# A change to a kernel

A Trainium2 kernel in Tile. Each change is traced through the code before it is run; then its result is given, and at the end why.

## The inputs

From the reference program:

~~~python
D_MODEL = 2048
BATCH = 1
SEQ = 256
DEPTH = 1
N_MIXERS = 3
N_HEADS = 16
HEAD_DIM = D_MODEL // N_HEADS
D_FF = 4 * D_MODEL
CONV_WIDTH = 31
MOBA_BLOCK = 256
MOBA_TOPK = 3
MOBA_Q_CHUNK = 16
FOX_Q_BLOCK = 128
NORM_EPS = 1e-6
NEG_INF = -1e30
LAYER_MIXERS = tuple(i % N_MIXERS for i in range(DEPTH))
N_CONV = LAYER_MIXERS.count(0)
N_MOBA = LAYER_MIXERS.count(1)
N_FOX = LAYER_MIXERS.count(2)
kernel_name = 'hybrid_conv_moba_fox_decoder'
_drawn_inputs = setup_inputs
def setup_inputs(seed: int = 0) -> dict:
    key = jax.random.key(seed)
    ks = iter(jax.random.split(key, 32))
    d = D_MODEL
    sd = d ** -0.5
    return {
        'x': _normal(next(ks), (BATCH, SEQ, d), 1.0),
        'c': _normal(next(ks), (BATCH, d), 1.0),
        'norm1_g': 1.0 + _normal(next(ks), (DEPTH, d), 0.02),
        'norm2_g': 1.0 + _normal(next(ks), (DEPTH, d), 0.02),
        'mod_w': _normal(next(ks), (DEPTH, d, 6 * d), 0.5 * sd),
        'mod_b': _normal(next(ks), (DEPTH, 6 * d), 0.02),
        'mlp_w1': _normal(next(ks), (DEPTH, d, D_FF), sd),
        'mlp_w2': _normal(next(ks), (DEPTH, D_FF, d), D_FF ** -0.5),
        'conv_w_in': _normal(next(ks), (N_CONV, d, 2 * d), sd),
        'conv_b_in': _normal(next(ks), (N_CONV, 2 * d), 0.02),
        'conv_dw_w': _normal(next(ks), (N_CONV, CONV_WIDTH, d), CONV_WIDTH ** -0.5),
        'conv_dw_b': _normal(next(ks), (N_CONV, d), 0.02),
        'conv_ln_g': 1.0 + _normal(next(ks), (N_CONV, d), 0.02),
        'conv_ln_b': _normal(next(ks), (N_CONV, d), 0.02),
        'conv_w_out': _normal(next(ks), (N_CONV, d, d), sd),
        'conv_b_out': _normal(next(ks), (N_CONV, d), 0.02),
        'moba_w_qkv': _normal(next(ks), (N_MOBA, d, 3 * d), sd),
        'moba_q_g': 1.0 + _normal(next(ks), (N_MOBA, HEAD_DIM), 0.02),
        'moba_k_g': 1.0 + _normal(next(ks), (N_MOBA, HEAD_DIM), 0.02),
        'moba_w_o': _normal(next(ks), (N_MOBA, d, d), sd),
        'fox_w_in': _normal(next(ks), (N_FOX, d, 4 * d + N_HEADS), sd),
        'fox_b_f': 2.0 + _normal(next(ks), (N_FOX, N_HEADS), 0.5),
        'fox_q_g': 1.0 + _normal(next(ks), (N_FOX, HEAD_DIM), 0.02),
        'fox_k_g': 1.0 + _normal(next(ks), (N_FOX, HEAD_DIM), 0.02),
        'fox_w_o': _normal(next(ks), (N_FOX, d, d), sd),
    }
def setup_inputs(seed=0):
    import zlib
    import numpy as np
    out = dict(_drawn_inputs(seed))
    spreads = {}
    factors = {'norm1_g': 4.607,
     'norm2_g': 3.335,
     'conv_b_in': 4.783,
     'conv_ln_g': 4.246,
     'conv_ln_b': 4.767,
     'conv_b_out': 2.942,
     'conv_dw_b': 7.004}
    for name, (base, spread) in spreads.items():
        noise = np.random.default_rng([zlib.crc32(name.encode()), seed]).standard_normal(out[name].shape)
        drawn = base * np.exp(spread * noise) if base else spread * noise
        out[name] = jnp.asarray(drawn.astype(out[name].dtype))
    for name, factor in factors.items():
        out[name] = (out[name] * factor).astype(out[name].dtype)
    return out
~~~

## The kernel

This version passes the check below. Parts that the changes do not touch are left out, as marked.

~~~python
from contextlib import ExitStack
from itertools import chain
import concourse.bass as bass
import concourse.tile as tile
from concourse import mybir
from concourse._compat import with_exitstack
F32 = mybir.dt.float32
F32R = mybir.dt.float32r
AF = mybir.ActivationFunctionType
ALU = mybir.AluOpType
PSUM = bass.MemoryType.PSUM
P = 128
T = 256
D = 2048
KT = D // P
# ... lines 16 to 24 left out
    ("dwb", KT), ("lng", KT), ("lnb", KT), ("b_out", KT), ("dww", KT * TAPS), ("ident", P), ("fold", 2 * P), ("same", 32),
):
    VEC[_name] = _at
    _at += _n
NVEC = _at
SH1, SC1, G1, SH2, SC2, G2 = range(6)
GROUPS = [[4 * w + b for b in range(4)] for w in (G1, SC2)]
ROWS = [nb for g in GROUPS for nb in g]
# ... lines 33 to 50 stand in the diff
ROOM = 6
COLS_IN = 3
HI_ON_DVE = (2, 5)
COLS_FIRST = 1
# ... lines 55 to 67 stand in the diff
GATES = [(2, 3)] + [(0, 2)] * 6
CHUNKS = 8
AHEAD = 5
NATIVE_AT_FIRST = [("U", 0), ("U", 1), ("B", 0)]
SUM_BY_DMA = ("U", 0)
SLOTS = [(0, name) for name in "PRCAQB"] + [(1, "P"), (0, "U")] + [(1, name) for name in "RCAQBU"]
SUMS = {"R": "C", "Q": "A", "U": "B"}
PLACES = [[(5, (0, 0, 0)), (14, (0, 0, 1)), (21, (0, 1)), (28, (0, 2))]]
# ... lines 76 to 79 left out
def conv_block(ctx: ExitStack, tc: tile.TileContext, x, vec, dwq, c_row, mod_r, mod_c, w_first, w_in, w_out, w1, w2, out):
    nc = tc.nc
    const = ctx.enter_context(tc.tile_pool(name="const", bufs=1))
    wts = ctx.enter_context(tc.tile_pool(name="wts", bufs=1))
    acts = ctx.enter_context(tc.tile_pool(name="acts", bufs=1))
    scratch = ctx.enter_context(tc.tile_pool(name="scratch", bufs=1, space=bass.MemoryType.DRAM))
    tmp = ctx.enter_context(tc.tile_pool(name="tmp", bufs=2))
    ps = ctx.enter_context(tc.tile_pool(name="ps", bufs=2, space=PSUM))
# ... lines 88 to 91 left out
    nc.scalar.dma_start(v, vec[:, 0:soon])
    early_scope = tc.tile_pool(name="early", bufs=1)
    early = early_scope.__enter__()
    v2 = early.tile([P, NVEC - soon], F32, name="v2")
    dwq_sb = early.tile([P, 32 * len(PE_TILES)], F32, name="dwq_sb")
    def col(name, j=0, n=1):
        at = VEC[name] + j
        return v[:, at : at + n] if at < soon else v2[:, at - soon : at - soon + n]
    ubufs = [early.tile([P, PAD + T + 1], F32, name=f"u{i}") for i in range(EARLY_U)]
# ... lines 101 to 117 left out
    for i in range(2):
        p = ps.tile([P, 2, 2 * T], F32, name="mm", bufs=2)
# ... lines 120 to 125 left out
    state = {"used": 0}
    modc = const.tile([P, 6 * KT], F32, name="modc")
    nc.gpsimd.memset(modc, 0.0)
    for w in (SC1, G1, SC2, G2):
        nc.vector.tensor_scalar(col("modb", w * KT, KT), col("modb", w * KT, KT), 1.0, None, op0=ALU.add)
# ... lines 131 to 135 left out
    table(AF.Abs_reciprocal_sqrt, cond[:, KT - 1, 0:1])
    def urgent():
        return tc.high_priority(offset=URGENT)
    HALF = KT // 2
    raw = {}
    parts = {}
    unsplit = {}
# ... lines 143 to 150 stand in the diff
    def source(key):
        kind = key[0]
        if kind == "mod":
            return mod_r[ROWS.index(key[1]), key[2]]
        if kind == "col":
# ... lines 156 to 163 stand in the diff
            return w1[key[1], key[2], key[3]]
        if kind == "down":
            return w2[key[1], key[2], key[3]]
# ... lines 167 to 174 stand in the diff
            tag = home(key)
            waiting[tag] += 1
            if tag == "raw":
# ... lines 178 to 190 stand in the diff
                raw[key] = v2
                with tc.issue_after(state["load"].ins):
                    state["load"] = nc.sync.dma_start(dwq_sb, dwq)
            with tc.issue_after(state["load"].ins) if "load" in state else ExitStack():
                if tag == "hl":
# ... lines 196 to 201 stand in the diff
                        state["load"] = nc.sync.dma_start(raw[key][:, HALF:], source(key)[:, HALF:])
                else:
                    state["load"] = nc.sync.dma_start(raw[key], source(key))
    def take(key):
        assert order[state["used"]] == key, (order[state["used"]], key)
        state["used"] += 1
# ... lines 208 to 214 stand in the diff
        halves = parts.setdefault(key, [])
        for h in only:
            ks = slice(h * HALF, (h + 1) * HALF)
            hi = wts.tile([P, HALF, P], F32R, name="hi", bufs=6)
            lo = wts.tile([P, HALF, P], F32R, name="lo", bufs=6)
            with tc.issue_after(state["silu"]) if key == ("out", 1, 1) else tc.issue_after(state["hi_end"]) if key == ("up", 0, 1, 0) else tc.issue_after(state["guessed"]) if key == ("up", 0, 1, 1) else tc.issue_after(state["act_copied"]) if key == ("out", 1, 0) else tc.issue_after(state["scaled"] if key[2] == 0 else state["hi_end"]) if key[0] == "out" and key[1] > 1 else ExitStack():
                state["w_hi"] = nc.scalar.activation(hi, w[:, ks, :], AF.Copy).ins
            by = nc.vector if (key, h) in ON_DVE else engine
            if key == ("up", 0, 0, 1):
                lows_due.append((lo, w[:, ks, :], hi))
                halves.append((hi, lo))
                continue
            with tc.issue_after(state["e_end"]) if key[0] == "out" and engine is nc.vector else ExitStack():
                end = by.tensor_tensor(lo, w[:, ks, :], hi.bitcast(F32), op=ALU.subtract)
            if by is nc.gpsimd:
                state["pool"] = end.ins
            halves.append((hi, lo))
    def split_act(dst, src, on_act=True):
        if on_act:
            state["hi_end"] = nc.scalar.activation(dst[:, :, 0:T], src, AF.Copy).ins
        else:
            nc.vector.tensor_copy(dst[:, :, 0:T], src)
        state["lo_end"] = nc.vector.tensor_tensor(dst[:, :, T : 2 * T], src, dst[:, :, 0:T].bitcast(F32), op=ALU.subtract).ins
    def mm(p, c, key, acts_of, ks=range(KT), merged=False):
        halves = parts[key]
        for k in ks:
            hi, lo = halves[k // HALF]
            m = acts_of[k // 2][:, k % 2, :]
            if merged:
                out_p, begin, end = p[:, c, 0:T], k == 0, k == KT - 1
                w = hi[:, k % HALF, :]
                nc.tensor.matmul(out_p, w, m[:, 0:T], start=begin, stop=False)
                nc.tensor.matmul(out_p, w, m[:, T : 2 * T], start=False, stop=False)
                state["mm_end"] = nc.tensor.matmul(out_p, lo[:, k % HALF, :], m[:, 0:T], start=False, stop=end)
                continue
            nc.tensor.matmul(p[:, c, :], hi[:, k % HALF, :], m, start=(k == 0), stop=(k == KT - 1))
            state["mm_end"] = nc.tensor.matmul(
# ... lines 252 to 257 stand in the diff
        for k in range(KT):
            hi, lo = halves[k // HALF]
            high, low = highs[k // ROOM][:, k % ROOM, begin : SHIFTS + T], lows[k // HALF][:, k % HALF, :]
            all_p, main_p = p[:, c, begin : SHIFTS + T], p[:, c, SHIFTS : SHIFTS + T]
            w = hi[:, k % HALF, :]
            nc.tensor.matmul(all_p, w, high, start=k == 0, stop=False, skip_group_check=True)
            nc.tensor.matmul(main_p, w, low, start=False, stop=False, skip_group_check=True)
            state["mm_end"] = nc.tensor.matmul(
                all_p, lo[:, k % HALF, :], high, start=False, stop=k == KT - 1, skip_group_check=True
            )
            yield
    def mm_tokens(p, job):
        for k in range(HALF):
            hi, lo = [w[:, 4 * (k % 2) : 4 * (k % 2) + 4, :].rearrange("p k n -> p (k n)")
                      for w in parts[job + (k // 4,)][k // 2 % 2]]
            at = HALF * (job[2] % 2) + k
            m = hl[at // 2][:, at % 2, :]
            for t in range(2):
                three(p[:, t, :], [m[:, n : n + P] for n in (t * P, T + t * P)], (hi, lo), at == 0, at == KT - 1)
    def three(p, x_parts, w_parts, begin, end, grouped=True):
        (x_hi, x_lo), (w_hi, w_lo) = x_parts, w_parts
        nc.tensor.matmul(p, x_hi, w_hi, start=begin, stop=False, skip_group_check=not grouped)
        nc.tensor.matmul(p, x_hi, w_lo, start=False, stop=False, skip_group_check=not grouped)
        state["three_end"] = nc.tensor.matmul(p, x_lo, w_hi, start=False, stop=end, skip_group_check=not grouped)
    def turn(k2):
        b = two()
# ... lines 284 to 286 left out
    def ordered(engine, op):
        with tc.issue_after(last_on[engine]) if engine in last_on else ExitStack():
            last_on[engine] = op().ins
# ... lines 290 to 299 left out
    def load_blocks(w, flat, by):
        engine = nc.scalar if by == "act" else nc.gpsimd
        ordered(by, lambda: engine.dma_start(w.rearrange("p (a m) -> p a m", a=4), flat.rearrange("a i g m -> (i g) a m")))
# ... lines 303 to 305 left out
    def views(dst, t, w):
        hi, lo = [dst[:, :, n : n + P].rearrange("p k (a n) -> p k a n", a=4) for n in (t * P, T + t * P)]
        return hi, lo, w.rearrange("p (a k n) -> p k a n", a=4, k=4)
    def u_high(dst, t, w):
        hi, _, src = views(dst, t, w)
        on_act_next(hi, src, AF.Copy)
    def u_low(dst, t, w):
        hi, lo, src = views(dst, t, w)
        on_dve_next(nc.vector.tensor_tensor, lo, src, hi.bitcast(F32), op=ALU.subtract)
# ... lines 315 to 322 left out
        nc.vector.tensor_tensor(lo, src, hi.bitcast(F32), op=ALU.subtract)
# ... lines 324 to 347 left out
        at = HALF * kh + k
        return [hl[at // 2][:, at % 2, n : n + P] for n in (t * P, T + t * P)]
    def whole_of(ev, k):
        _, chunk, name, s, a = ev
# ... lines 352 to 358 left out
    for at, places in enumerate(PLACES):
# ... lines 360 to 372 left out
    def needs(j):
# ... lines 374 to 376 left out
        if ev[0] == "down":
            _, chunk, n, c, a = ev
# ... lines 379 to 391 left out
        if key not in held_raw:
# ... lines 393 to 407 left out
    def load_e(chunk, s):
        key = quad_key(chunk, s, "P")
        for a in range(2):
            ks = slice(a * HALF, (a + 1) * HALF)
            ordered("pool", lambda: nc.gpsimd.dma_start(e_tiles[s][:, ks], source(key)[:, ks]))
        for a in range(2):
            ks = slice(a * HALF, (a + 1) * HALF)
# ... lines 415 to 417 left out
    def weights_of(ev):
        ks = slice(ev[4] * HALF, (ev[4] + 1) * HALF)
        if ev[0] == "down":
            _, chunk, n, c, a = ev
            return raw_of(("down", chunk // 2, 2 * n + chunk % 2, c))[:, ks]
        _, chunk, name, s, a = ev
# ... lines 424 to 426 left out
    def add_weights(ev):
        _, chunk, name, s, a = ev
        if chunk > 1 and (name, s) == SUM_BY_DMA:
            return
        ks = slice(a * HALF, (a + 1) * HALF)
# ... lines 432 to 442 left out
    def prepare_high(j):
# ... lines 444 to 446 left out
        with urgent():
            w = weights_of(ev)
            whole = native(ev)
            hi = lo = None
            if not whole:
                hi = wts.tile([P, HALF, P], F32R, name="hi", bufs=6)
                lo = wts.tile([P, HALF, P], F32R, name="lo", bufs=6)
                on_act_next(hi, w, AF.Copy)
            prepared[j] = w, whole, hi, lo
    def prepare_low(j):
# ... lines 457 to 459 left out
        w, whole, hi, lo = prepared.pop(j)
# ... lines 461 to 480 left out
    def mlp():
        tt = nc.vector.tensor_tensor
        whole = ps.tile([P, 2, 2 * T], F32, name="mm", bufs=2)
        spare = ps.tile([P, 2, 2 * T], F32, name="mm", bufs=2)
# ... lines 485 to 507 left out
        def turn(j, ticks, dst, t, b, w, by="act"):
            stored, loaded, relu, high, low = ticks
# ... lines 510 to 543 left out
        def slot(j, ev):
            _, chunk, name, s, a = ev
# ... lines 546 to 558 left out
        def down(j, ev):
            _, chunk, n, c, a = ev
# ... lines 561 to 636 left out
    def mod_chunk(nb, kg):
# ... lines 638 to 640 left out
        begin, end = b == 0 and kg == 0, b == len(group) - 1 and kg == 3
        if begin:
            mod_finish()
            row_ps.append(ps.tile([P, 512], F32, name="row", bufs=1))
# ... lines 645 to 656 left out
        row_ps.append(ps.tile([P, 512], F32, name="row", bufs=1))
# ... lines 658 to 664 left out
        p = ps.tile([P, 512], F32, name="row", bufs=1)
# ... lines 666 to 670 left out
    def mod_bias(at, n, src):
        cs = slice(at, at + n)
# ... lines 673 to 683 left out
            p = ps.tile([P, 512], F32, name="row", bufs=1)
# ... lines 685 to 692 left out
    def mod_col_halves(at):
# ... lines 694 to 696 left out
        for h in range(2):
            ks = slice(h * HALF, (h + 1) * HALF)
# ... lines 699 to 724 left out
    def mods(keys):
        for key in keys:
            if key[0] == "mod":
                mod_chunk(*key[1:])
            else:
                mod_col(key[1])
    def mcol(which, k):
        return modc[:, which * KT + k : which * KT + k + 1]
    def column_sum(p, tiles, first=True, last=True):
# ... lines 734 to 737 left out
    def inverse_root(ms, src, scale, r, then=None):
# ... lines 739 to 752 left out
        nc.vector.scalar_tensor_tensor(ms, src, EPS / scale, q, op0=ALU.add, op1=ALU.mult)
        nc.vector.scalar_tensor_tensor(r, ms, 3.0 / scale, guess, op0=ALU.subtract, op1=ALU.mult)
# ... lines 755 to 757 left out
    def ps_two():
        return ps.tile([P, 2, T], F32, name="acc", bufs=2)
    def two():
        return tmp.tile([P, 2, T], F32, name="two", bufs=6)
    def pair_of(tiles, k2):
        if tiles is xs:
# ... lines 764 to 767 left out
    hl = [None] * HALF
    def new_hl(k2):
        hl[k2] = acts.tile([P, 2, 2 * T], F32R, name="hl", bufs=HALF)
        return hl[k2]
    def scaled(k2, r):
        n = two()
        nc.vector.tensor_tensor(n, pair_of(xs, k2), spread(r), op=ALU.mult)
        return n
    def modulate(k2, n, sh, sc, h):
        for c in range(2):
            k = 2 * k2 + c
            if c and k2 in SCALED_ON_DVE:
                nc.vector.tensor_scalar(h[:, c, :], n[:, c, :], amps[sc][:, k : k + 1], mcol(sh, k), op0=ALU.mult, op1=ALU.add)
# ... lines 781 to 783 left out
    def squares(src, s=None):
        s = cp.tile([P, 4, T], F32, name="sq", bufs=1) if s is None else s
# ... lines 786 to 789 left out
    jobs = [("in", i) for i in range(KT)] + [("out", i) for i in range(HALF)]
    jobs += [("up", 0, i) for i in range(4)]
    def by_tokens(job):
        return job[0] == "up" and job[2] > 1
    quota = {("in", i): n for i, n in enumerate(LATE_IN)}
    quota.update({("out", i): LATE_OUT[i] for i in range(HALF)})
    after = {}
    for job in jobs:
        n = quota.get(job, 0)
        after[job], late = late[:n], late[n:]
        if job == ("in", KT - 1):
            rows_in_hl += after[job][ROWS_IN_HL]
            rows_early += after[job][ROWS_EARLY]
            after[job] = cols_in + after[job]
    assert not late
    def by_col(k):
# ... lines 806 to 818 stand in the diff
        if n == KT - 1:
            order += parts_early
        if job == ("out", 0):
            order += [("x", 0)]
        order += after[job]
    order += chain(*plan)
    def splits(job):
        for c in range(2):
            if job + (c,) in parts_early:
                continue
# ... lines 829 to 840 stand in the diff
    top_up()
    p = ps.tile([P, 512], F32, name="small", bufs=1)
    for k2 in range(HALF):
        s = two()
        if k2 < HALF // 2:
            nc.scalar.activation(s, pair_of(xs, k2), AF.Square)
        else:
# ... lines 848 to 851 left out
    mods(by_col(0))
    with urgent():
        part = two()[:, 0, :]
        nc.scalar.activation(part, p[:, 0:T], AF.Copy)
        p = ps.tile([P, 512], F32, name="row", bufs=1)
        nc.tensor.matmul(p[:, 0:T], ones, part, start=True, stop=True)
        r1 = start_pool.tile([P, T], F32, name="r")
        rms_factor(p[:, 0:T], p[:, T : 2 * T], r1, 32)
    def pair(p):
        return p.rearrange("p (c t) -> p c t", c=2)
    held = []
    for _ in range(2):
# ... lines 864 to 882 stand in the diff
            mod_col_halves(at)
        else:
            in_order(lambda: mod_col(at))
    def act_low(k):
        c = k % 2
        dst, src = hl[k // 2][:, c, :], scaled_out[k]
        in_order(lambda: nc.vector.tensor_tensor(dst[:, T : 2 * T], src, dst[:, 0:T].bitcast(F32), op=ALU.subtract))
    def scaled_pair(k2):
        n = two()
        in_order(lambda: nc.vector.tensor_tensor(n, pair_of(xs, k2), spread(r1), op=ALU.mult))
        return n
    for k in range(KT):
# ... lines 895 to 909 stand in the diff
        h = h2[:, c, :]
        nc.scalar.activation(h, n[:, c, :], AF.Identity, scale=amps[SC1][:, k : k + 1], bias=mcol(SH1, k))
        if k == 10:
# ... lines 913 to 919 stand in the diff
    cp = conv_pool.__enter__()
    cv_pool = tc.tile_pool(name="cvs", bufs=1, side="right")
    cvp = cv_pool.__enter__()
    cvs = [cvp.tile([P, 4, T], F32, name=f"cv{i}") for i in range(4)]
    cz = cvp.tile([P, KT, 35], F32, name="cz")
    nc.gpsimd.memset(cz, 0.0)
    nc.gpsimd.tensor_copy(cz[:, :, 3], c_silu)
    def cv(k):
        return cvs[k // 4][:, k % 4, :]
    u = {}
    ubufs += [cp.tile([P, PAD + T + 1], F32, name=f"u{i}") for i in range(EARLY_U, 9)]
# ... lines 931 to 934 left out
    def tap(out, acc, ct, j):
        s, w = tap_of(ct, j)
        if j == 0:
            nc.vector.tensor_scalar(out, s, w, col("dwb", ct), op0=ALU.mult, op1=ALU.add)
        elif acc is None and ct < UNSHIFTED:
            nc.vector.tensor_scalar(out, s, w, None, op0=ALU.mult)
        elif acc is None:
            nc.vector.scalar_tensor_tensor(out, s, w, state["small"][:, T : 2 * T], op0=ALU.mult, op1=ALU.add)
        else:
            nc.vector.scalar_tensor_tensor(out, s, w, acc, op0=ALU.mult, op1=ALU.add)
    def join(out, acc, s):
        nc.vector.tensor_tensor(out, acc, s, op=ALU.add)
    def conv_steps(ct):
        acc = ps.tile([P, 2, T], F32, name="acc", bufs=2)
        rest = cp.tile([P, T], F32, name="rest", bufs=2)
# ... lines 950 to 954 left out
    on_dve = [ct for ct in range(KT) if ct not in PE_TILES and ct != POOL_TILE]
    def stream():
        tail = iter(())
        for ct in on_dve:
            steps = conv_steps(ct)
            for _ in range((TAPS - 1) // 2):
                next(steps)
                yield
                if next(tail, tail) is not tail:
                    yield
            for _ in tail:
                yield
            tail = steps
        for _ in tail:
            yield
    conv_taps = stream()
    def advance(n):
        for _ in range(n):
# ... lines 973 to 979 left out
        for at in range(done, done + n, 2):
# ... lines 981 to 997 left out
    def find_shift():
        state["small"] = ps.tile([P, 512], F32, name="small", bufs=1)
# ... lines 1000 to 1004 left out
    def add_shift(tiles, n):
        by = state["small"][:, None, T : 2 * T].to_broadcast([P, n, T])
        nc.vector.tensor_tensor(tiles, tiles, by, op=ALU.add)
    def sum_round(pairs, first=False, last=()):
# ... lines 1009 to 1019 left out
        st = ps.tile([P, 2, 2 * T], F32, name="mm", bufs=2)
# ... lines 1021 to 1029 left out
    def copy_wide(ct, on_act=(0, 1), on_dve=()):
        if ct not in wides:
            wides[ct] = cp.tile([P, 4, T + 28], F32, name="wide", bufs=2)
        for q in range(4):
            for g in range(4):
# ... lines 1035 to 1039 left out
                elif part in on_act:
                    state["act_copied"] = nc.scalar.activation(dst, src, AF.Copy).ins
    diags = {}
    def make_diag(ct):
        diags[ct] = cp.tile([P, 32, 32], F32, name="diag", bufs=2)
        at = PE_TILES.index(ct)
# ... lines 1046 to 1052 left out
    def pe_conv(ct, sq=None, between=None):
        wide = wides.pop(ct)
        diag = diags.pop(ct)
        p = ps.tile([P, 2, 2 * T], F32, name="mm", bufs=2)[:, 0, 0:T] if sq is None else ps_two()[:, 0, :]
        if sq is not None:
            nc.tensor.matmul(p, col("ident", 0, P), state["shift"], start=True, stop=False)
        for m in range(8):
            if between is not None and m == LAST_TAPS:
                between()
            for g in range(4):
                with tc.issue_after(state["stats_end"].ins) if between is not None else ExitStack():
                    state["conv_end"] = nc.tensor.matmul(
                        p[32 * g : 32 * g + 32, :], diag[:, 8 * g + m, :], wide[:, g, 4 * m : 4 * m + T],
                        start=(m == 0 and sq is None), stop=(m == 7),
                    )
        with urgent():
            if ct == 14:
                state["cv14"] = nc.vector.scalar_tensor_tensor(
                    cv(ct), p, col("dwb", ct), state["shift"], op0=ALU.add, op1=ALU.add
                ).ins
            elif sq is None:
                nc.scalar.activation(cv(ct), p, AF.Identity, bias=col("dwb", ct))
            else:
                state["cv15"] = nc.vector.tensor_scalar(cv(ct), p, col("dwb", ct), None, op0=ALU.add).ins
                nc.scalar.activation(sq, p, AF.Square, bias=col("dwb", ct))
    def gate(i, t2):
        sg = two()[:, 0, :]
        state["sg"] = nc.scalar.activation(sg, t2[:, 1, :], AF.Sigmoid, bias=col("b_in", KT + i))
        u[i] = ubufs[i % len(ubufs)]
        nc.vector.scalar_tensor_tensor(
            u[i][:, PAD : PAD + T], t2[:, 0, :], col("b_in", i), sg, op0=ALU.add, op1=ALU.mult
        )
        return sg
    def mix(ct):
        pe_conv(ct)
        if ct == SHIFT - 1:
            find_shift()
    with urgent():
        split_w(jobs[HELD] + (0,), nc.gpsimd)
# ... lines 1092 to 1104 stand in the diff
        if n < HELD:
            continue
        for ct in CONV_AT.get(n, ()) + ((15,) if n == KT - 1 else ()):
            make_diag(ct)
        if n < len(jobs) - 1:
            splits(jobs[n + 1])
        else:
            for j in range(AHEAD):
                prepare(j)
        if n in COPY_AT:
            with tc.issue_after(state["sg"].ins) if n == HELD else ExitStack():
                copy_wide(COPY_AT[n])
        if n == KT - 1:
            for key in parts_early:
                unsplit[key] = take(key)
# ... lines 1120 to 1125 stand in the diff
            sums = ps.tile([P, 2, 2 * T], F32, name="mm", bufs=2)
        plain = kind == "up" and job[1] == 0 and i < UNSCALED
        if job == ("up", 0, 0):
            first = mm_shifted(p, 0, job + (0,), False)
            for _ in range(SIDE):
                next(first)
            shift_row(shown.pop(job + (0,)))
            fold_shift()
            for _ in chain(first, mm_shifted(p, 1, job + (1,))):
                pass
        elif plain:
            for _ in chain(*[mm_shifted(p, c, job + (c,)) for c in range(2)]):
                pass
        elif job in K_OUTER:
            for k2 in range(HALF):
                for c in range(2):
                    mm(p, c, job + (c,), hl, range(2 * k2, 2 * k2 + 2), True)
        elif kind == "in":
            rows = list(after[job]) if i < KT - 1 else []
# ... lines 1145 to 1157 stand in the diff
            mm_tokens(sums, job)
            state["mm_end"] = state["three_end"]
        else:
            for c in range(2):
                mm(p, c, job + (c,), hl, merged=kind == "out")
# ... lines 1163 to 1169 stand in the diff
            if n == KT - 4:
# ... lines 1171 to 1177 stand in the diff
                with tc.issue_after(state["mm_end"].ins):
                    mix(ct)
            advance(ADVANCE.get(n, 0))
            if n in PAIRS_AT:
                pool_pairs(PAIRS_AT[n])
            if n == KT - 2:
                with tc.issue_after(state["mm_end"].ins):
# ... lines 1185 to 1190 left out
            sq15 = two()
            with tc.issue_after(state["conv_end"].ins):
                stats(2)
            sq = cp.tile([P, 4, T], F32, name="sq", bufs=1)
            sums = two()[:, 0, :]
# ... lines 1196 to 1198 left out
            def last_sums():
                with urgent(), tc.issue_after(state["conv_end"].ins):
                    sum_round([(cv(k), sq[:, k - 12, :]) for k in (12, 13)], last=(1,))
                    sum_round([(cv(14), sq[:, 2, :])], last=(0,))
                with urgent():
                    state["sums"] = nc.scalar.activation(sums, state["small"][:, 0:T], AF.Copy).ins
            with tc.issue_after(state["stats_end"].ins):
                pe_conv(15, sq15[:, 1, :], last_sums)
            for at, after_op in enumerate(("cv14", "cv15")):
                state["e_end"] = state[after_op]
                mods(cols_in[COLS_FIRST + at : COLS_FIRST + at + 1])
                if at == 0:
                    for key in parts_early:
                        split_w(key, nc.vector)
            with tc.issue_after(state["sums"]):
                table(AF.Abs_reciprocal_sqrt, sq[:, 2, 0:1])
            rows = after[job][COLS_IN:]
# ... lines 1216 to 1218 left out
            with tc.issue_after(state["sum_end"].ins):
                mods(rows[:1])
# ... lines 1221 to 1223 left out
            room["x"] = 1
# ... lines 1225 to 1234 left out
                factor = ps.tile([P, 512], F32, name="small", bufs=1)
# ... lines 1236 to 1274 left out
        if kind == "out":
            if i == 0:
                xs = take(("x", 0))
            t2 = p[:, :, 0:T]
# ... lines 1279 to 1290 left out
            last = urgent() if i == HALF - 1 else ExitStack()
# ... lines 1292 to 1310 left out
            high = highs[-1][:, at % ROOM : at % ROOM + 2, SHIFTS:]
# ... lines 1312 to 1323 left out
            if i == IN_PSUM[0]:
                state["cond"] = []
                for h in range(2):
                    half = ps.tile([P, 2, 2 * T], F32, name="mm", bufs=2).rearrange("p a b -> p (a b)")
# ... lines 1328 to 1336 left out
            if i == HALF - 1:
              with urgent():
                mod_finish()
                cs = slice(SH2 * KT, SH2 * KT + KT)
# ... lines 1341 to 1349 left out
                sp = ps.tile([P, 512], F32, name="small", bufs=1)
# ... lines 1351 to 1353 left out
        elif kind == "up":
# ... lines 1355 to 1358 left out
            if plain:
                with urgent():
                    t2 = two()
                    a = two()
                    begin = i == 0
                    ends = slice(2 * i + begin, 2 * i + 2)
                    nc.scalar.activation(shw[:, begin:], p[:, begin:, 1], AF.Copy)
                    nc.vector.tensor_tensor(shc[:, ends], p[:, begin:, 0], shw[:, begin:], op=ALU.add)
                    nc.vector.tensor_tensor(t2, p[:, :, SHIFTS : SHIFTS + T], spread(sqacc), op=ALU.mult)
                    for c in range(2):
                        at = 2 * i + c
                        nc.scalar.activation(t2[:, c, :], t2[:, c, :], AF.Relu, bias=shc[:, at : at + 1])
                    nc.scalar.activation(a, t2, AF.Square)
# ... lines 1372 to 1374 left out
            elif i == 3:
# ... lines 1376 to 1379 left out
            mods(after[job])
            if i == 1:
                room_two = [flat_two() for _ in range(6)] + [tmp.tile([P, 512], F32, name="rowsb", bufs=1)]
                combos = {name: mp.tile([P, HALF, 2 * P], F32R, name="s", bufs=5) for name in "RCQ"}
                e_tiles += [mp.tile([P, KT, P], F32, name="s", bufs=5) for _ in range(2)]
# ... lines 1385 to 1390 left out
def kernel(x, c, norm1_g, norm2_g, mod_w, mod_b, mlp_w1, mlp_w2, conv_w_in, conv_b_in, conv_dw_w,
           conv_dw_b, conv_ln_g, conv_ln_b, conv_w_out, conv_b_out, **unused):
    import numpy as np
    import concourse.bacc as bacc
    from concourse.bass_utils import run_bass_kernel_spmd
    def cols(a):
        return np.asarray(a).reshape(-1, P).T
    def blocks(w):
        kk, n = w.shape
        return np.ascontiguousarray(w.reshape(kk // D, KT, P, n // P, P).transpose(3, 0, 2, 1, 4))
    dww = np.asarray(conv_dw_w)[0].reshape(TAPS, KT, P).transpose(2, 1, 0).reshape(P, KT * TAPS)
    taps = np.zeros((32, D), np.float32)
    taps[:TAPS] = np.asarray(conv_dw_w)[0]
    dwq = taps.reshape(8, 4, KT, 4, 32).transpose(1, 4, 2, 3, 0).reshape(P, KT, 32)[:, list(PE_TILES)]
    dwq = np.ascontiguousarray(dwq.reshape(P, 32 * len(PE_TILES)))
    pick = np.tile(np.eye(32, 4, dtype=np.float32), (4, 1))
    fold = np.zeros((P, 2 * P), np.float32)
    fold[: P // 2, :P] = fold[P // 2 :, P:] = 1.0 / 32
    m = np.asarray(mod_w)[0]
    mod_r = m.reshape(4, 4, P, 24, 512).transpose(3, 0, 2, 1, 4)[ROWS]
    mod_c = m.T.reshape(6 * KT, P, D)[COLS]
# ... lines 1412 to 1417 stand in the diff
    w2 = turned_rows.transpose(0, 5, 1, 2, 4, 3, 6)
    w2 = w2.reshape(w2.shape[:-1] + (2, 2, 4, 32)).swapaxes(-3, -2)
    w2 = np.ascontiguousarray(w2.reshape(QUARTERS, KT // 2, 2, P, KT, P))
    w1_tiles = blocks(np.asarray(mlp_w1)[0])[0 : KT // 4, 0]
    w1 = np.asarray(mlp_w1)[0].reshape(2, 2, 4, P, QUARTERS, 4, 512).transpose(4, 5, 0, 1, 3, 2, 6)
    w1 = np.ascontiguousarray(w1.reshape(QUARTERS, KT // 2, 2, P, KT, P))
    w1[0, 0:2] = w1_tiles.reshape(2, 2, P, KT, P)
    arrays = {
        "x": np.ascontiguousarray(np.asarray(x)[0].T.reshape(KT, P, T).transpose(1, 0, 2)),
        "vec": np.ascontiguousarray(np.concatenate(
            [cols(c), cols(norm1_g), cols(norm2_g), cols(mod_b), pick, cols(conv_b_in), cols(conv_dw_b),
             cols(conv_ln_g), cols(conv_ln_b), cols(conv_b_out), dww, np.eye(P, dtype=np.float32), fold, np.tile(np.eye(32, dtype=np.float32), (4, 1))], axis=1)),
        "dwq": dwq,
        "c_row": np.ascontiguousarray(np.asarray(c).reshape(1, KT, P)),
        "mod_r": np.ascontiguousarray(mod_r.reshape(len(ROWS), 4, P, KT, P)),
        "mod_c": np.ascontiguousarray(mod_c.reshape(len(COLS), P, KT, P)),
        "w_first": w_first,
        "w_in": w_in,
        "w_out": blocks(np.asarray(conv_w_out)[0])[:, 0],
# ... lines 1437 to 1440 left out
    aps = [nc.dram_tensor(n, a.shape, F32, kind="ExternalInput").ap() for n, a in arrays.items()]
    out = nc.dram_tensor("out", (P, 2, D), F32, kind="ExternalOutput").ap()
# ... lines 1443 to 1446 left out
    y = y.reshape(P, 2, KT // 2, 4, 2, 32).transpose(1, 0, 2, 4, 3, 5)
    return np.ascontiguousarray(y.reshape(T, D))[None]
~~~

## The check

Each version is built for the chip and then run in the instruction-level simulator with its race detector on. The run must end, and the outputs must be finite and agree with the reference within bounds. A version can fail by a data race, a semaphore race, a deadlock, NaN or inf, wrong values, a read of memory that it has not written, or a refusal by the build. The simulator fills memory that was never written with NaN and refuses most reads of bytes that still belong to an earlier tile. Tile gives a tile its slot at its first write; tiles of one tag take their slots in the order in which the code first writes them, while other ready work may be reordered; a deadlock over slots is found when the kernel is built. The race detector takes semaphore waits and drains, with what follows from them, as order. Queue order serves between TensorE's matmuls and transposes, except in the row-tile case below; on another engine it does not order a compute instruction's write after an earlier compute instruction's read, whatever the distance. It also counts as data races, when nothing orders them, two engines on one PSUM bank and 32-partition quadrant, reads included; two matmuls from different row tiles of one tiling mode into one bank and quadrant; and two Pool instructions in which different Q7 cores both read or both write the same 16 partitions, the cores being counted from each operand's start partition. A wait on an engine's compute instruction covers its earlier compute instructions. Most reads of SBUF or PSUM bytes last written under another tensor's name are refused, padding included.

## Change 1, to the kernel above

~~~diff
--- before.py
+++ after.py
@@ -33,18 +33,18 @@
 COLS = [w * KT + k for k in range(KT) for w in (SC1, SH1)]
 COLS += [w * KT + k for w in (SH2, G2) for k in range(KT)]
 RAW = 5
-FIRST = 4
-PE_TILES = (0, 1, 2, 10, 12, 14, 15)
+FIRST = 3
+PE_TILES = (0, 1, 2, 10, 11, 12, 14, 15)
 POOL_TILE = 9
-CONV_AT = {9: (0,), 10: (1,), 11: (2,), 12: (10,), 14: (12,), 15: (14,)}
+CONV_AT = {8: (0,), 9: (1,), 10: (2,), 12: (10,), 13: (11,), 14: (12,), 15: (14,)}
 PAIRS_AT = {9: 4, 10: 4, 11: 4, 12: 4}
-ADVANCE = {7: 24, 8: 34, 9: 34, 10: 34, 11: 34, 12: 32, 13: 37, 14: 99}
+ADVANCE = {6: 12, 7: 14, 8: 32, 9: 32, 10: 32, 11: 20, 12: 23, 13: 22, 14: 99}
 SHIFT = 2
-COPY_AT = {8: 0, 9: 1, 10: 2, 11: 10, 13: 12}
+COPY_AT = {7: 0, 8: 1, 9: 2, 11: 10, 12: 11, 13: 12}
 LAST_TAPS = 6
 PADDING = 960
 UNSHIFTED = 7
-LATE_IN = [0] * 8 + [4, 4, 4, 4, 3, 4, 1, 8]
+LATE_IN = [0] * 8 + [3, 3, 4, 5, 3, 3, 3, 8]
 LATE_OUT = [2, 1, 2, 2, 2, 2, 1, 1]
 SHIFTS = 2
 SCALED_ON_DVE = range(2, 6)
@@ -55,13 +55,18 @@
 ROWS_EARLY = slice(0, 2)
 ROWS_IN_HL = slice(2, 6)
 URGENT = 400
-HELD = 8
+HELD = 7
+QUAD = 4
+UNITS = {QUAD + n: (HELD + n, 0) for n in range(4)}
+UNITS.update({2 * QUAD + 2 * n + q: (HELD + 4 + n, q) for n in range(3) for q in range(2)})
+DONE = {i: {q for j, q in UNITS.values() if j == i} for i in range(HELD, KT)}
+NATIVE_STEPS = set(range(QUAD)) | {KT - 2, KT - 1}
 EARLY_U = 5
 UNSCALED = 2
 K_OUTER = [("out", 0), ("up", 0, 1)]
 SIDE = 14
-ON_DVE = [(("in", HELD, 0), 0), (("out", 0, 1), 1)]
-SPLIT_STEPS = range(KT - 4, KT)
+ON_DVE = [(("out", 0, 1), 1)]
+SPLIT_STEPS = range(KT - 2, KT)
 SPLIT_LOADS = [("col", w * KT + k) for k in SPLIT_STEPS for w in (SC1, SH1)] + [("first", KT - 1)]
 POOLED = [("out", i) for i in range(6)]
 IN_PSUM = range(1, 6)
@@ -143,8 +148,8 @@
     lows_due = []
     shown = {}
     order = []
-    waiting = {"raw": 0, "first": 0, "vec": 0, "x": 0, "hl": 0, "early": 0}
-    room = {"raw": RAW + 1, "first": FIRST + 1, "vec": 1, "x": 0, "hl": 0, "early": 2}
+    waiting = {"raw": 0, "first": 0, "unit": 0, "vec": 0, "x": 0, "hl": 0, "early": 0}
+    room = {"raw": RAW + 1, "first": FIRST + 1, "unit": 4, "vec": 1, "x": 0, "hl": 0, "early": 2}
     rows_in_hl = []
     rows_early = []
     todo = []
@@ -156,8 +161,10 @@
             return mod_c[COLS.index(key[1])]
         if kind == "first":
             return w_first[key[1]]
+        if kind == "unit":
+            return w_in[2 * (key[1] - HELD), :, HALF * key[2] : HALF * key[2] + HALF]
         if kind == "in":
-            return w_in[key[1] + key[2] * KT]
+            return w_in[2 * (key[1] - HELD) + key[2]]
         if kind == "out":
             return w_out[2 * key[1] + key[2]]
         if kind == "up":
@@ -167,8 +174,10 @@
         if kind == "x":
             return x
         return vec[:, soon:]
+    def halves_of(key):
+        return [h for h in range(2) if key[0] != "in" or key[1] == KT - 1 or 2 * key[2] + h not in DONE.get(key[1], ())]
     def home(key):
-        return key[0] if key[0] in ("first", "x", "vec") else "hl" if key in rows_in_hl else "early" if key in rows_early else "raw"
+        return key[0] if key[0] in ("first", "unit", "x", "vec") else "hl" if key in rows_in_hl else "early" if key in rows_early else "raw"
     def top_up():
         while todo and waiting[home(todo[0])] < room[home(todo[0])]:
             key = todo.pop(0)
@@ -178,13 +187,15 @@
                 raw[key] = wts.tile([P, KT, P], F32, name="raw", bufs=RAW)
             elif tag == "first":
                 raw[key] = start_pool.tile([P, 2 * HELD, P], F32, name="first", bufs=FIRST)
+            elif tag == "unit":
+                raw[key] = start_pool.tile([P, HALF, P], F32, name="unit", bufs=3)
             elif tag == "hl":
                 raw[key] = [
                     acts.tile([P, 2, 2 * T], F32R, name="hl", bufs=HALF).bitcast(F32).rearrange("p a (k n) -> p (a k) n", n=P)
                     for _ in range(2)
                 ]
             elif tag == "early":
-                raw[key] = cp.tile([P, KT, P], F32, name="early", bufs=2)
+                raw[key] = early.tile([P, KT, P], F32, name="early", bufs=2)
             elif tag == "x":
                 raw[key] = x_pool.tile([P, KT, T], F32, name="x1")
             else:
@@ -196,6 +207,9 @@
                     first_half = nc.sync.dma_start(raw[key][0], source(key)[:, 0:HALF])
                     with tc.issue_after(first_half.ins):
                         state["load"] = nc.sync.dma_start(raw[key][1], source(key)[:, HALF:])
+                elif key[0] == "in" and len(halves_of(key)) == 1:
+                    ks = slice(halves_of(key)[0] * HALF, halves_of(key)[0] * HALF + HALF)
+                    state["load"] = nc.sync.dma_start(raw[key][:, ks], source(key)[:, ks])
                 elif key in SPLIT_LOADS or key[0] == "down" or key[0] == "up" and key[1:3] not in [(0, n) for n in range(4)]:
                     first_half = nc.sync.dma_start(raw[key][:, 0:HALF], source(key)[:, 0:HALF])
                     with tc.issue_after(first_half.ins):
@@ -208,7 +222,10 @@
         waiting[home(key)] -= 1
         top_up()
         return raw.pop(key)
-    def split_w(key, engine, only=(0, 1)):
+    def split_w(key, engine):
+        only = halves_of(key)
+        if not only:
+            return
         w = unsplit.pop(key) if key in unsplit else take(key)
         if key == ("up", 0, 0, 0):
             shown[key] = w
@@ -252,6 +269,18 @@
                 p[:, c, T : 2 * T], lo[:, k % HALF, :], m[:, 0:T], start=False, stop=(k == KT - 1),
                 skip_group_check=True,
             )
+    def mm_quad(p, q, hi, lo, begin, end):
+        for c in range(2):
+            for kk in range(QUAD):
+                k = QUAD * q + kk
+                m = hl[k // 2][:, k % 2, :]
+                at = QUAD * c + kk
+                first, last = begin and c == kk == 0, end and kk == QUAD - 1
+                nc.tensor.matmul(p[:, c, :], hi[:, at, :], m[:, 0:T], start=first, stop=False, skip_group_check=True)
+                nc.tensor.matmul(p[:, c, :], hi[:, at, :], m[:, T : 2 * T], start=False, stop=False, skip_group_check=True)
+                state["mm_end"] = nc.tensor.matmul(
+                    p[:, c, :], lo[:, at, :], m[:, 0:T], start=False, stop=last, skip_group_check=True
+                )
     def mm_shifted(p, c, key, shifted=True):
         halves = parts[key]
         begin = 0 if shifted else SHIFTS
@@ -806,13 +835,16 @@
         return [("col", SC1 * KT + k), ("col", SH1 * KT + k)]
     def held_w(*ks):
         return [("first", k) for k in ks]
+    def unit_w(k):
+        return [("unit",) + UNITS[k]] if k in UNITS else []
     for k in range(KT):
-        order += by_col(k) + held_w(k)
+        order += by_col(k) + unit_w(k) + held_w(k)
     order += [jobs[HELD] + (0,), ("vec", 0), jobs[HELD] + (1,)]
+    wanted = {job + (c,) for job in jobs for c in range(2) if halves_of(job + (c,))}
     parts_early = [("out", 1, 0)]
     for n, job in enumerate(jobs):
         if n >= HELD and n < len(jobs) - 1:
-            order += [jobs[n + 1] + (c,) for c in range(2) if jobs[n + 1] + (c,) not in order]
+            order += [jobs[n + 1] + (c,) for c in range(2) if jobs[n + 1] + (c,) not in order and jobs[n + 1] + (c,) in wanted]
         if n == len(jobs) - 1:
             plan = script()
             order += chain(*[next(plan) for _ in range(AHEAD)])
@@ -829,12 +861,6 @@
             on_pool = job[0] == "in" or job in POOLED
             with urgent():
                 split_w(job + (c,), nc.gpsimd if on_pool else nc.vector)
-    def evac(p, cs=slice(0, 2), out=None):
-        t1 = two()[:, cs, :]
-        t2 = two()[:, cs, :] if out is None else out
-        nc.scalar.activation(t1, p[:, cs, T : 2 * T], AF.Copy)
-        nc.vector.tensor_tensor(t2, p[:, cs, 0:T], t1, op=ALU.add)
-        return t2
     early_at = order.index(("out", 0, 0))
     todo += [key for key in order[:early_at] if key not in rows_early] + rows_early
     todo += [key for key in order[early_at:] if key not in rows_early]
@@ -864,19 +890,55 @@
         p = ps.tile([P, 2, 2 * T], F32, name="mm", bufs=2)
         held += [pair(p[:, n, :]) for n in range(2)]
     held += [ps.tile([P, 2, T], F32, name="acc", bufs=2) for _ in range(2)]
-    held += [pair(ps.tile([P, 512], F32, name=name, bufs=1)) for name in ("small", "row")]
+    held += [pair(ps.tile([P, 512], F32, name="small", bufs=1))]
+    partial_tiles = [early.tile([P, KT, P], F32, name="early", bufs=2) for _ in range(2)]
+    partials = {
+        HELD + n: partial_tiles[n // 4].rearrange("p (a c b) n -> p a c (b n)", a=4, c=2)[:, n % 4] for n in range(len(UNITS) - 3)
+    }
     def in_order(op):
         with tc.issue_after(state["dve"].ins) if "dve" in state else ExitStack():
             state["dve"] = op()
-    def first_mm(k, h):
+    def halved(w, n):
+        hi = wts.tile([P, HALF, P], F32R, name="hi", bufs=6)
+        lo = wts.tile([P, HALF, P], F32R, name="lo", bufs=6)
+        nc.scalar.activation(hi[:, 0:n], w, AF.Copy)
+        nc.gpsimd.tensor_tensor(lo[:, 0:n], w, hi[:, 0:n].bitcast(F32), op=ALU.subtract)
+        return hi, lo
+    def next_on_pe(op):
+        with tc.issue_after(state["step_end"].ins) if "step_end" in state else ExitStack():
+            return op()
+    def unit_mm(k):
+        i, q = UNITS[k]
+        hi, lo = unit_parts.pop(k)
+        qs = sorted(DONE[i])
+        if q == qs[0]:
+            state["rolling"] = pair(ps.tile([P, 512], F32, name="row", bufs=1))
+        next_on_pe(lambda: mm_quad(state["rolling"], q, hi, lo, q == qs[0], q == qs[-1]))
+        state["step_end"] = state["mm_end"]
+        if q == qs[-1]:
+            nc.scalar.activation(partials[i], state["rolling"], AF.Copy)
+    def first_parts(k):
         w = take(("first", k))
-        with tc.issue_after(state["step_end"].ins) if k else ExitStack():
-            for n in range(HELD):
-                for c in range(2):
-                    step = nc.tensor.matmul(
-                        held[n][:, c, :], w[:, 2 * n + c, :], h, start=k == 0 and c == 0, stop=k == KT - 1, skip_group_check=True
-                    )
-        state["step_end"] = step
+        if k in NATIVE_STEPS:
+            return w
+        return [halved(w[:, HELD * n : HELD * n + HELD], HELD) for n in range(2)]
+    def first_mm(k, h, w):
+        def into(j):
+            return held[j // 2][:, j % 2, :]
+        def passes():
+            if k in NATIVE_STEPS:
+                return [(into(j), w[:, j, :], h) for j in range(2 * HELD)]
+            h_hi, h_lo = [hl[k // 2][:, k % 2, n : n + T] for n in (0, T)]
+            high = [(into(j), w[j // HELD][0][:, j % HELD, :], h) for j in range(2 * HELD) for h in (h_hi, h_lo)]
+            return high + [(into(j), w[j // HELD][1][:, j % HELD, :], h_hi) for j in range(2 * HELD)]
+        def multiply():
+            for n, (p, a, b) in enumerate(passes()):
+                step = nc.tensor.matmul(
+                    p, a, b, start=k == 0 and n % 2 == 0, stop=k == KT - 1, skip_group_check=True
+                )
+            return step
+        state["step_end"] = next_on_pe(multiply)
+    unit_parts = {}
     scaled_out = {}
     def take_col(at):
         if ("col", at) in SPLIT_LOADS:
@@ -895,15 +957,17 @@
         c = k % 2
         if k:
             take_col(SC1 * KT + k)
-        if k and k not in SPLIT_STEPS:
+        if k and (k not in SPLIT_STEPS or k - 1 not in NATIVE_STEPS):
             act_low(k - 1)
+            if k - 1 not in NATIVE_STEPS:
+                first_mm(k - 1, None, w)
         if c == 0:
             n = scaled_pair(k // 2) if k not in SPLIT_STEPS else ahead
             h2 = two()
             new_hl(k // 2)
         if k:
             take_col(SH1 * KT + k)
-        if k in SPLIT_STEPS:
+        if k in SPLIT_STEPS and k - 1 in NATIVE_STEPS:
             act_low(k - 1)
         if c and k + 1 in SPLIT_STEPS:
             ahead = scaled_pair((k + 1) // 2)
@@ -913,7 +977,13 @@
             table(AF.Sigmoid, h[:, 0:1])
         state["hi_end"] = nc.scalar.activation(hl[k // 2][:, c, 0:T], h, AF.Copy).ins
         scaled_out[k] = h
-        first_mm(k, h)
+        if k in UNITS:
+            unit_parts[k] = halved(take(unit_w(k)[0]), HALF)
+        w = first_parts(k)
+        if k in UNITS:
+            unit_mm(k)
+        if k in NATIVE_STEPS:
+            first_mm(k, h, w)
     act_low(KT - 1)
     start_scope.__exit__(None, None, None)
     conv_pool = tc.tile_pool(name="conv", bufs=1)
@@ -1092,13 +1162,13 @@
         take(("vec", 0))
         with tc.issue_after(state["w_hi"]):
             gate(0, held[0])
-        for i in range(1, 6):
+        for i in range(1, HELD - 2):
             gate(i, held[i])
         with tc.issue_after(state["sg"].ins):
             split_w(jobs[HELD] + (1,), nc.gpsimd)
-        with tc.issue_after(state["w_hi"]):
-            gate(6, held[6])
-        gate(7, held[7])
+        for i in range(HELD - 2, HELD):
+            with tc.issue_after(state["w_hi"]):
+                gate(i, held[i])
     advance(ADVANCE[HELD - 1])
     nc.vector.tensor_scalar(col("lng", 0, KT), col("lng", 0, KT), -4.0, None, op0=ALU.mult)
     for n, job in enumerate(jobs):
@@ -1120,6 +1190,8 @@
         kind, i = job[0], job[-1]
         if kind == "out" and i > 0:
             p = ps_two()
+        elif job == ("in", HELD):
+            p = pair(ps.tile([P, 512], F32, name="row", bufs=1))
         elif not by_tokens(job):
             p = ps.tile([P, 2, 2 * T], F32, name="mm", bufs=2)
         if by_tokens(job) and i == 2:
@@ -1145,13 +1217,19 @@
             if i == KT - 1:
                 state["e_end"] = state["copied"]
                 mods(cols_in[:COLS_FIRST])
-            for c in range(2) if i < KT - 1 else (1, 0):
-                for ks in (range(HALF), range(HALF, KT)):
-                    mm(p, c, job + (c,), hl, ks, i == KT - 1)
+            if i < KT - 1:
+                qs = [q for q in range(KT // QUAD) if q not in DONE[i]]
+                p2 = p if i == HELD else pair(p[:, 0, :])
+                for n_at, q in enumerate(qs):
+                    half = q % 2 if len(halves_of(job + (q // 2,))) == 2 else 0
+                    mm_quad(p2, q, *parts[job + (q // 2,)][half], n_at == 0, n_at == len(qs) - 1)
+                    some = -(-len(rows) // (len(qs) - n_at))
                     with tc.issue_after(state["mm_end"].ins):
-                        mods(rows[:1])
-                    del rows[:1]
-            if i == KT - 1:
+                        mods(rows[:some])
+                    del rows[:some]
+            else:
+                for c in (1, 0):
+                    mm(p, c, job + (c,), hl, merged=True)
                 room["hl"] = len(rows_in_hl)
                 top_up()
         elif by_tokens(job):
@@ -1163,7 +1241,9 @@
         mod_finish()
         if kind == "in":
             with urgent():
-                gate(i, evac(p, out=p[:, :, 0:T]) if i < KT - 1 else p[:, :, 0:T])
+                if i < KT - 1 and DONE[i]:
+                    nc.vector.tensor_tensor(p2, p2, partials[i], op=ALU.add)
+                gate(i, p2 if i < KT - 1 else p[:, :, 0:T])
                 if i >= KT - 2:
                     copy_wide(i, (0,), (1,) if i == KT - 1 else ())
                     state["copied"] = state["act_copied"]
@@ -1171,7 +1251,7 @@
                 add_shift(cvs[0], 4)
                 add_shift(cvs[1][:, 0:3, :], 3)
             if n == KT - 2:
-                add_shift(cvs[2][:, 2:3, :], 1)
+                add_shift(cvs[2][:, 2:4, :], 2)
             if n == KT - 1:
                 add_shift(cvs[3][:, 0:1, :], 1)
             for ct in CONV_AT.get(n, ()):
@@ -1412,6 +1492,10 @@
     w_in = blocks(np.asarray(conv_w_in)[0])[:, 0]
     tiles = [n + c * KT for n in range(HELD) for c in range(2)]
     w_first = np.ascontiguousarray(w_in[tiles].transpose(2, 1, 0, 3))
+    both = np.stack([w_in[0:KT], w_in[KT:]], 2)
+    quads = both[HELD : KT - 1].reshape(KT - 1 - HELD, P, 2, 2, 2, QUAD, P).transpose(0, 3, 1, 4, 2, 5, 6)
+    w_in = np.ascontiguousarray(np.concatenate(
+        [quads.reshape(-1, P, KT, P), both[KT - 1].transpose(1, 0, 2, 3)], axis=0))
     w2 = np.asarray(mlp_w2)[0].reshape(QUARTERS, 2, 2, 4, P, 4, 512).copy()
     turned_rows = w2.reshape(QUARTERS, 2, 2, 4, 4, 32, 4, 512).transpose(0, 1, 2, 4, 5, 3, 6, 7).reshape(w2.shape)
     turned_rows[0, 0, 0] = w2[0, 0, 0]
~~~

### Trace

1. Hunks in order, without judgement.
 - Constants: HELD 8→7, FIRST 4→3; PE_TILES gains 11; CONV_AT, COPY_AT, ADVANCE and LATE_IN move. New QUAD, UNITS, DONE, NATIVE_STEPS. SPLIT_STEPS becomes 14..15.
 - `waiting`/`room` gain "unit" (room 4, bufs 3). `source` re-indexes w_in.
 - `halves_of`, `home`, top_up: "unit" in start_pool; "early" moves from cp to the early pool; half loads.
 - `split_w` loses `only`. `mm_quad` is new.
 - The order gains unit keys and is filtered by `wanted`; `evac` goes.
 - Held tiles: the "row" bank leaves `held`; partial tiles appear under tag "early".
 - `halved`, `next_on_pe`, `unit_mm`, `first_parts` and a new `first_mm`; the step loop changes.
 - Gates 0..6. Job 7 runs in "row", "in" jobs 8..14 in one bank each, all through mm_quad, with the partials of jobs 7..13 added by VectorE.
 - add_shift takes tiles 10 and 11 at n=14. The host repacks w_in.

2. Host packing. `both` is (16,P,2,16,P). `both[7:15]` reshapes to (8,P,c2,a2,b2,4,P) and transposes to (8,a,P,b,c,4,P). Flat entry 2(i-7)+a has inner index 8b+4c+kk. mm_quad reads `at = QUAD * c + kk` in half b of tile a, with q=2a+b. The unit source takes entry 2(i-7), range 8q..8q+8, for q in {0,1}, which is a=0, b=q. Job 15 follows at 16+c, which is 2(15-7)+c. The indices agree.

3. UNITS is k=4..7→(7..10,0), k=8,9→(11,0/1), 10,11→(12,·), 12,13→(13,·). DONE[7]={0}, DONE[11]={0,1}, DONE[14] is empty. `halves_of(("in",7,0))`=[1]: the DMA fills 8..15 of the tile and the split reads h=1 only. `half = ... else 0` picks its single pair. ("in",11,0) has no halves; it is absent from the order through `wanted`, and split_w returns before take. The take assertion holds in both places.

4. Take order in the step loop. The order is SC1, SH1, unit, first for each k. The code takes SC1, SH1, `take(unit_w(k)[0])`, then `take(("first", k))`. Equal. Afterwards ("in",7,0), vec, ("in",7,1), also equal. LATE_IN sums to 32 before (4·4+3+4+1+8) and after (3+3+4+5+3+3+3+8). `some` ends with a divisor of 1, so every row is taken.

5. Are low halves written before use? act_low(k-1) runs at k=1..13, at k=14 because 13 is not native, and at k=15 by the second condition; act_low(15) follows the loop. At k=14 the second condition is false, so nothing runs twice. unit_mm(4) reads hl[0..1], whose last low is act_low(3), called earlier at k=4. Quad 1 reads k=4..7 at k=9 or later. first_mm(k-1) uses the previous trip's w, for k-1=4..13. At k=14 `ahead` was made at k=13. Closed.

6. Accumulation bits. The Trainium skill's PSUM page states that a starting matmul clears bits over the whole bank, on the 32-partition quadrants it writes. Later split passes never start. mm_quad starts only with `begin and c == kk == 0`; c=1 finds clear bits and overwrites. For i=11, q=0 starts at k=8 and q=1 adds at k=9, with no second start. Job 15 uses merged mm with each c in its own bank. Correct.

7. Banks: mm takes 4, acc 2, small 1, row 1, so 8. Held 0..6 covers seven. The rolling row tile is evacuated by `nc.scalar.activation(partials[i], ...)` and only then replaced; k=13 is the last. Job 7 takes row, and LATE_IN[7]=0, so no row chunk opens beside it. Its gate precedes the first chunk at n=8. A later group calls mod_finish at its own begin.

8. Slots. hi/lo need at most three tiles per step of six, and each consumer is coded before the sixth-next write. The fourth unit load waits for unit k=4, whose loads precede it on the sync chain. The "early" tag is written first by partial 0 (k=4), partial 1 (k=11), then the row loads. Those loads wait for partials[13], read at n=13. What sits ahead of them on the chain includes all "in" weights; what sits behind starts at ("out",0,0). No cycle. The early pool opened before conv and stands under it, so it should outlive cp on that side.

9. Operand rules. The Pool subtraction has only SBUF operands. `tensor_tensor(p2, p2, partials[i])` has one PSUM and one SBUF input on VectorE, and writes fp32. The partial views rearrange 16×128 to 4×2×256; seven partials fill 4+3 of them. Legal.

10. Space. In the start phase first+unit is 3·7168+3·4096=33792 B against 4·8192=32768 B, and the early tag adds 16384 B. In the conv phase that tag only changes pool, plus 128 B of dwq_sb. With a 16384 B x and r of 1024 B, the start-phase part is 51200 B; printed conv tiles without "early" are about 46.6 KB. The start phase may now be the peak by about 4.5 KB, but where x lies, PADDING's use and the other conv tiles are left out. The total cannot be formed.

11. Convolution windows. Nine u buffers: gate 9 overwrites u0, copied at n=7; gate 10 overwrites u1, copied at 8; u2 is copied at 9. Wide 10/11/12 are copied at 11/12/13, after gates 10/11/12, and used at 12/13/14. At most two wides are live. find_shift is now at n=9, and tile 7, the first shifted DVE tile, starts after about 108 yields, in n=10.

12. DVE tiles are 3..8 and 13. Cumulative advances are 12, 26, 58, 90, 122, 142, 165, 187, 286. With R yields remaining after the first 15 of a tile, tile index t starts after 15+(t-1)(15+R). Tile 13 (t=6) starts at 90+5R; R=16 gives 170, beyond 165, so u[13] exists. u3..u6 are read well before gates 12..15.

13. Is tile 6 complete when `add_shift(cvs[1][:, 0:3, :], 3)` runs at n=12, before that step's advance? Advances so far are 142. With 16 remaining yields and a join after the last one, join runs on advance 140. If join itself yields, it is advance 143 and would be late. The body of conv_steps is left out, so this cannot be settled; it is the tightest count. Tiles 10 and 11 are mixed at n=12 and 13, before the n=14 shift; tile 12 at n=14, before the n=15 one.

14. The index algebra, accumulation bits, bank use and slot order all close. What remains open is the step-13 margin and the step-10 space, and neither is shown to fail by a printed line. The riskiest new access is the VectorE read of partials beside the reuse of their tag; it closes because the row loads stand behind all "in" loads in `todo`. The forecast is a pass, with wrong order around tile 6 or lack of space as the alternatives.

Verdict before the run: it passes the check (chance of passing: 69 in 100).

### Result

The version passed the check. It also gave the right result on a Trainium2 chip.

## Why change 1 passed

A near version read memory that it had not written, or went out of bounds:

~~~text
RuntimeError: Attempt to read data for sbuf tensor hl_325 (id: 69) accessed memory that's uninitialized
~~~

From that version to this one:

~~~diff
--- before.py
+++ after.py
@@ -960,4 +960,6 @@
         if k and (k not in SPLIT_STEPS or k - 1 not in NATIVE_STEPS):
             act_low(k - 1)
+            if k - 1 not in NATIVE_STEPS:
+                first_mm(k - 1, None, w)
         if c == 0:
             n = scaled_pair(k // 2) if k not in SPLIT_STEPS else ahead
@@ -981,5 +983,6 @@
         if k in UNITS:
             unit_mm(k)
-        first_mm(k, h, w)
+        if k in NATIVE_STEPS:
+            first_mm(k, h, w)
     act_low(KT - 1)
     start_scope.__exit__(None, None, None)
~~~

The most fragile place is the order of a step's low half and its split matmuls. For a split step k, one of 4..13, `first_mm` reads `hl[k // 2][:, k % 2, n : n + T] for n in (0, T)`. The high columns 0..T are written in trip k. The low columns T..2T are written only by `act_low(k)`, which the code reaches in trip k+1.

The near version called `first_mm(k, h, w)` at the end of every trip. At k=4, the first step outside `NATIVE_STEPS`, it read the low columns of an `hl` tile before their write. The message names `hl_325` as uninitialized; that this is step 4's tile is likely, since the id is not mapped to a step.

The passing version calls `first_mm(k - 1, None, w)` directly after `act_low(k - 1)`, with `w` still holding the previous trip's parts. It keeps the call at the trip's end only under `if k in NATIVE_STEPS:`. Those steps multiply the unsplit `h` and read no `hl`. The last split step, 13, is served at k=14, because `k - 1 not in NATIVE_STEPS` opens the first condition there.

The rule, that Tile takes dependencies from accesses in code order and a read coded before its write gets no producer, shows in the message and the code.

The trace in hindsight. Step 5 decided it: it closed exactly the order the near version breaks, with the correct ranges 4..13 and 1..15.

Step 8 is false in two places. "partial 1 (k=11)": `UNITS[9]` is (11, 1), so `partials[11]`, the first write of the second tile, comes at k=9. "Those loads wait for partials[13]": the first tile holds partials 7..10, so the first row load waits only for the read of `partials[10]`; only the second waits for `partials[13]`.

Steps 8, 10 and 13 leaned on left-out lines: the early pool's close, the space total and the yields of `conv_steps` (16 was assumed). The pass settles that the build found space and that no failing order at tile 6 arose; it does not give the margins.

To carry over. When a multiply changes from an unsplit operand to high and low parts, check for each step that the call writing the low part stands before the multiply in the code, above all where that write is deferred to the next trip and at the first and last split steps.
